# A change to a kernel

A Trainium2 kernel in raw Bass. Each change is traced through the code before it is run; then its result is given, and at the end why.

## The inputs

From the reference program:

~~~python
D_MODEL = 1024
BATCH = 1
SEQ = 256
DEPTH = 1
CTX_LEN = 256
GRID_W = 64
D_MIX = 1024
HEAD_DIM = 64
N_Q_HEADS = 8
N_KV_HEADS = 2
Q_PER_KV = N_Q_HEADS // N_KV_HEADS
D_ATTN = N_Q_HEADS * HEAD_DIM
D_KV = N_KV_HEADS * HEAD_DIM
N_GM_GROUPS = 8
GM_GROUP_DIM = 64
D_GM = N_GM_GROUPS * GM_GROUP_DIM
CHUNK = 128
Q_BLOCK = 128
D_IN = D_ATTN + 2 * D_KV + 2 * D_GM
ROPE_THETA = 10000.0
N_EXPERTS = 16
CAPACITY_FACTOR = 2
EXPERT_FF = 2048
EPS = 1e-6
DEPTH_2 = 2
QBLOCK = 128
WINDOW = 128
MLA_HEADS = D_MODEL // 128
MLA_Q_RANK = D_MODEL // 4
MLA_KV_RANK = D_MODEL // 8
MLA_NOPE = 64
MLA_ROPE = 32
MLA_V = 64
SWA_HEADS = D_MODEL // 128
SWA_KV_HEADS = SWA_HEADS // 4
SWA_HEAD_DIM = 64
FOX_HEADS = D_MODEL // 64
FOX_HEAD_DIM = 64
FOX_WIDTH = FOX_HEADS * FOX_HEAD_DIM
FORGET_BIAS_INIT = 2.0
EVEN_WIDTH = MLA_HEADS * MLA_V + SWA_HEADS * SWA_HEAD_DIM
ODD_SPLITS = (FOX_WIDTH, FOX_WIDTH, FOX_WIDTH, FOX_HEADS, FOX_WIDTH)
N_EVEN = (DEPTH_2 + 1) // 2
def setup_inputs(seed=0):
    out = dict(first_inputs(seed))
    for name, value in second_inputs(seed + 1).items():
        if name != "x":
            out[name + "_2"] = value
    return out
def setup_inputs(seed=0):
    import zlib
    import numpy as np
    out = dict(_drawn_inputs(seed))
    spreads = {}
    factors = {'q_gain': 8.0,
     'k_gain': 8.0,
     'v_gain': 3.978,
     'b_s': 4.162,
     'e_g_in_2': 3.283,
     'e_g_q_a_2': 8.0,
     'e_g_kv_a_2': 5.902,
     'e_sinks_2': 16.164,
     'o_g_in_2': 8.0,
     'o_b_f_2': 8.0}
    for name, (base, spread) in spreads.items():
        noise = np.random.default_rng([zlib.crc32(name.encode()), seed]).standard_normal(out[name].shape)
        drawn = base * np.exp(spread * noise) if base else spread * noise
        out[name] = __import__('jax').numpy.asarray(drawn.astype(out[name].dtype))
    for name, factor in factors.items():
        out[name] = (out[name] * factor).astype(out[name].dtype)
    return out
~~~

## The kernel

This version passes the check below. Parts that the changes do not touch are left out, as marked.

~~~python
from contextlib import ExitStack
import numpy as np
import concourse.bass as bass
from concourse import mybir
F32 = mybir.dt.float32
I32 = mybir.dt.int32
F32R = mybir.dt.float32r
ACT = mybir.ActivationFunctionType
ALU = mybir.AluOpType
AX = mybir.AxisListType
P = 128
D = 1024
T = 256
# ... lines 14 to 24 left out
S_RT, S_QG, S_KG, S_SINK, S_BF, S_WR, S_WF, S_END = np.cumsum([K_END, 107, 64, 64, 8, 16, 128, 128]).tolist()
# ... lines 26 to 54 left out
    def take(self, *args, **kw):
        return self
# ... lines 57 to 62 left out
    def mark(self, *names):
        self.n += 1
        for name in names:
            self.events[name] = (self.sem, self.n)
        return self.sem, 1
    def wait_ge(self, *names):
        for name in names:
            if name is None:
                continue
            sem, value = self.events.get(name, (None, 0)) if isinstance(self.e, Blank) else self.events[name]
            if self.passed.get(id(sem), 0) < value:
                self.passed[id(sem)] = value
                self.e.wait_ge(sem, value)
    def settle(self, instruction, *names):
        instruction.then_inc(*self.mark(*names))
        self.passed[id(self.sem)] = self.n
        self.e.wait_ge(self.sem, self.n)
class Banks:
    def __init__(self):
        self.of, self.was = {}, {}
        self.reset()
    def reset(self):
        self.turn, self.held, self.tenant = {}, set(), {}
    def take(self, key, group, hold=False):
        i = self.turn.get(group, 0)
        while group[i % len(group)] in self.held:
            i += 1
        self.turn[group] = i + 1
        b = group[i % len(group)]
        self.of[key] = b
        self.was[key] = ("out", self.tenant[b]) if b in self.tenant else None
        self.tenant[b] = key
        if hold:
            self.held.add(b)
        return b
# ... lines 98 to 102 left out
def body(ctx, nc, A, kin, out):
# ... lines 104 to 109 left out
    banks = Banks()
# ... lines 111 to 113 left out
    PS = ctx.enter_context(nc.psum_tensor("PS", [P, 8, 512], F32))
    def sb(name, *shape, dt=F32):
        return ctx.enter_context(nc.sbuf_tensor(name, [P, *shape], dt))
    KC = sb("KC", S_END)
    ident = KC[:, K_ID:K_ID + 128]
    tri = KC[:, K_TRI:K_TRI + 128]
    cmask = KC[:, K_CM:K_CM + 256]
# ... lines 121 to 127 left out
    X = sb("X", 2, D)
# ... lines 129 to 132 left out
    sinkb = KC[:, S_SINK:S_SINK + 8]
    bfb = KC[:, S_BF:S_BF + 16]
    bst = SG[:, 1, 0:512].rearrange("p (m i) -> p m i", m=4)
    XT = X[:].rearrange("p t (k q) -> p (t k) q", k=4)
    RT = KC[:, S_RT:S_RT + 107]
# ... lines 138 to 145 left out
    S = sb("S", SC)
# ... lines 147 to 149 left out
    def reg(off, *shape, of=S):
        n = int(np.prod(shape))
        assert off + n <= SC, (off, n)
        v = of[:, off:off + n]
        if len(shape) > 1:
            names = "abcd"[:len(shape)]
            v = v.rearrange("p (" + " ".join(names) + ") -> p " + " ".join(names),
                            **{k: s for k, s in zip(names, shape)})
        return v
    stn = [0]
    def col(n=1):
        stn[0] += n
        assert stn[0] <= 500
        return st[:, stn[0] - n:stn[0]]
# ... lines 164 to 169 left out
    ALL6 = (0, 1, 2, 3, 4, 5)
# ... lines 171 to 176 left out
    place, hilo, unit_sem, unit_of = {}, {}, {}, []
# ... lines 178 to 180 left out
    def unit(key, src, k, w, slot, hslot=None, off=0, hoff=0, share=None):
# ... lines 182 to 196 left out
        place[key] = view(ring[:, slot, :] if slot < NSLOT else reg(LENT[slot], SLOT), off, k, w)
# ... lines 198 to 233 left out
    for n, (key, w) in enumerate(later):
# ... lines 235 to 238 left out
    def used(key):
        return None if key is None else ("used", key)
# ... lines 241 to 244 left out
    c_gmix, c_gffn, c_ge, c_go = [RT[:, 8 * i:8 * i + 8] for i in (2, 3, 4, 5)]
    c_bmod, c_qa, c_kva, c_gf = RT[:, 48:96], RT[:, 96:98], RT[:, 98:99], RT[:, 99:107]
    XC = reg(6144, 2, D)
# ... lines 248 to 265 left out
    QN = reg(6144, 2, 512)
# ... lines 267 to 277 left out
    mx1, nm1, sm1 = col(16), col(16), col(16)
# ... lines 279 to 286 left out
    part = reg(13832, 256)
# ... lines 288 to 296 left out
    BIA = reg(14336, 8, 256)
# ... lines 298 to 325 left out
    HE = (regr(4096, 8, 256), extra(0, 8))
# ... lines 327 to 338 left out
    QK = reg(2048, 2, 8, 96)
    KM = reg(8192, 2, 8, 96)
    VM = reg(9728, 2, 8, 64)
    QMT = reg(10752, 8, 256)
# ... lines 343 to 350 stand in the diff
    KQR = regr(15488, 16)
    rs4 = col(2)
    HO = (regr(0, 8, 256), extra(0, 8))
    fl = col(32).rearrange("p (t h) -> p t h", t=2)
    F1, F2, F3, F4, F5 = [reg(14336 + 32 * i, 2, 16) for i in range(5)]
    QF = reg(2048, 8, 256)
# ... lines 357 to 363 stand in the diff
    def products(key, h, kk, wc, hc, swap=False):
        wh, wl = [w[:, kk, wc] for w in hilo[key]]
        hh, hl = h[0][:, kk, hc], h[1][:, kk, hc]
        return [(wh, hh), (wl, hh), (wh, hl)] if swap else [(hh, wh), (hh, wl), (hl, wh)]
    def out_of(i):
        return ("out", i)
    def hi_piece(act, key, c):
        hi, dst = hilo[key][0], place[key]
        step = max(1, hi.shape[1] // 4)
        act.wait_ge(("load", key))
        if hi_before[key] is not None and hi_before[key] != key:
            act.wait_ge(used(hi_before[key]))
        act.e.activation(hi[:, c:c + step, :], dst[:, c:c + step, :], ACT.Copy).then_inc(*act.mark(("hi", key, c)))
    def lo_piece(lane, key, c):
# ... lines 378 to 385 stand in the diff
    def hi_all(act, key):
        for c in pieces_of(key):
            hi_piece(act, key, c)
    def lo_all(lane, key):
        for c in pieces_of(key):
            lo_piece(lane, key, c)
    def transposes(pe, key, group, pieces, parts=P):
        b = banks.take(key, group)
        pe.wait_ge(banks.was[key])
        for i, in_ in enumerate(pieces):
            t = pe.e.transpose(PS[0:parts, b, 128 * i:128 * i + 128], in_, ident)
        t.then_inc(*pe.mark(key))
    def project(pe, key, ukey, h, tile, width, ks=range(8), o=0, final=False, first=()):
        b = banks.take(key, ALL6)
        pe.wait_ge(banks.was[key])
        for k in ks:
            pe.wait_ge(("split", ukey, k), first[k] if first else None)
            for n, (l_, r_) in enumerate(products(ukey, h, k, slice(o, o + width), slice(128 * tile, 128 * tile + 128))):
                m = pe.e.matmul(PS[:, b, 0:width], l_, r_, start=(k == ks[0] and n == 0), stop=(k == ks[-1] and n == 2))
        m.then_inc(*pe.mark(key, *([used(ukey)] if final else [])))
    def straight(pe, key, ukey, h, n2, final=False, ks=range(8), first=None):
        b = banks.take(key, ALL6)
        pe.wait_ge(banks.was[key])
        for nn in range(2):
            n = 2 * n2 + nn
            for k in ks:
                pe.wait_ge(("split", ukey, k), (first, k) if first else None)
                for m_, (l_, r_) in enumerate(products(ukey, h, k, slice(128 * n, 128 * n + 128), slice(0, 256), swap=True)):
                    m = pe.e.matmul(PS[:, b, 256 * nn:256 * nn + 256], l_, r_, start=(k == ks[0] and m_ == 0),
                                    stop=(k == ks[-1] and m_ == 2))
        m.then_inc(*pe.mark(key, *([used(ukey)] if final else [])))
    def copy_out(lane, key, dst, src, *names):
        if lane.name == "dve":
            lane.e.tensor_copy(dst, src).then_inc(*lane.mark(out_of(key), *names))
        else:
            lane.e.activation(dst, src, ACT.Copy).then_inc(*lane.mark(out_of(key), *names))
# ... lines 422 to 425 left out
    def rope(dve, name, dst1, dst2, x1, x2, c1, s2, s1, c2, tmp):
# ... lines 427 to 431 left out
        dve.e.tensor_tensor(dst1, dst1, tmp[0], ALU.subtract)
        dve.wait_ge((name, "d"))
# ... lines 434 to 443 stand in the diff
            nk = 128 * (i + 1)
            per = 512 // nk
            base = 8 * part if isinstance(part, int) else 0
            for h0 in range(base, base + 8, 2 * per):
                steps.append(dict(part=part, i=i, nk=nk, bank=m, first=h0 == base, last=h0 + 2 * per == base + 8,
                                  heads=[list(range(h0 + r, h0 + r + 2 * per, 2)) for r in range(2)]))
# ... lines 450 to 455 stand in the diff
        q = 2 * n + r - number
        return (a, "pv", q // 2, q % 2) if q >= 0 else None
    def columns(step, r, per_row):
        hs = step["heads"][r]
        return slice(per_row * step["i"] + hs[0], per_row * step["i"] + hs[-1] + 1, 2)
# ... lines 461 to 463 left out
    def values_flipped(pe, a, step, n, pt, number, value):
# ... lines 465 to 470 left out
        if step["first"]:
            pe.wait_ge(banks.was[o])
        nt = step["nk"] // 128
        for hh in range(len(step["heads"][0])):
            for s in range(nt):
                c = 128 * (nt * hh + s)
                for r in range(2):
                    h = step["heads"][r][hh]
                    m = pe.e.matmul(PS[64 * (h % 2):64 * (h % 2) + 64, b, 128 * (h % 8 // 2):128 * (h % 8 // 2) + 128],
                                    value(s, h), pt[(2 * n + r) % number][:, c:c + 128], start=s == 0, stop=s == nt - 1)
# ... lines 481 to 512 stand in the diff
        t.then_inc(*act.mark((a, "e", n, r)))
    def divide(dve, a, step, n, r, p, sm, cols, sinks=False):
        nk = step["nk"]
        dve.wait_ge((a, "e", n, r))
        if sinks:
            dve.settle(dve.e.tensor_tensor(sm[:, cols], sm[:, cols], esk[:, cols], ALU.add))
        dve.settle(dve.e.reciprocal(sm[:, cols], sm[:, cols]))
        for q in range(len(step["heads"][r])):
            c = slice(q * nk, q * nk + nk)
            i_ = cols.start + q * cols.step
            t = dve.e.tensor_scalar(p[:, c], p[:, c], sm[:, i_:i_ + 1], None, ALU.mult)
        t.then_inc(*dve.mark((a, "p", n, r)))
# ... lines 525 to 533 left out
        half = step["part"] if a == "o" else int(step["part"] == "swa")
# ... lines 535 to 537 left out
        hi, lo = [d[:, 4 * half:4 * half + 4, c] for d in dst]
# ... lines 539 to 550 left out
        for half in halves:
# ... lines 552 to 571 left out
    def gate_act(act, a, halves, splits):
        more = [(u, c) for u in splits for c in pieces_of(u)]
        for x, half in enumerate(halves):
            for y in range(8):
                n2, q = y // 4, y % 4
                if q == 3:
                    act.wait_ge(("gpre", a, half, n2))
                    d = SGT[:, 4 * half + 2 * n2:4 * half + 2 * n2 + 2, :]
                    v = PS[:, banks.of["gates", a, half, n2], :].rearrange("p (n t) -> p n t", n=2)
                    act.e.activation(v, d, ACT.Tanh, scale=0.5).then_inc(*act.mark(("tanh", a, half, n2)))
                if x == 1 and y < 4:
                    hi_piece(act, *more[y])
                yield
        for u, c in more[4:]:
            hi_piece(act, u, c)
            yield
    def gate_dve(dve, a, halves, late):
        for half in halves:
            for y in range(8):
                n2, q = y // 4, y % 4
                if q == 3:
                    dve.wait_ge(("gates", a, half, n2), ("rb", a))
                    v = PS[:, banks.of["gates", a, half, n2], :].rearrange("p (n t) -> p n t", n=2)
                    d = SGT[:, 4 * half + 2 * n2:4 * half + 2 * n2 + 2, :]
                    dve.e.tensor_tensor(d, v, bc(RB[:, 0, :], [P, 2, 256], 1), ALU.mult).then_inc(
                        *dve.mark(("gpre", a, half, n2)))
                    late.append((half, n2))
                yield
    def gate_finish(dve, a, late):
        while late:
            half, n2 = late.pop()
            key = ("gates", a, half, n2)
            dve.wait_ge(("tanh", a, half, n2))
            v = PS[:, banks.of[key], :].rearrange("p (n t) -> p n t", n=2)
            d = SGT[:, 4 * half + 2 * n2:4 * half + 2 * n2 + 2, :]
            dve.e.scalar_tensor_tensor(out=d, in0=v, scalar=1.0, in1=d, op0=ALU.add, op1=ALU.mult).then_inc(
                *dve.mark(("gate", a, half, n2), out_of(key)))
    def turn(side):
        next(side, None)
    def rest(side):
        for _ in side:
# ... lines 613 to 625 left out
        for key, src in unit_of:
# ... lines 627 to 629 left out
    def pe_program(pe):
# ... lines 631 to 686 left out
        for n2 in range(2):
# ... lines 688 to 750 left out
        side = beside()
# ... lines 752 to 799 left out
        for n2 in range(4):
# ... lines 801 to 925 left out
        for n2 in range(2):
# ... lines 927 to 940 left out
        pe.wait_ge(banks.was["vst"])
# ... lines 942 to 944 left out
        m.then_inc(*pe.mark("vst", used(("e", "kvs"))))
# ... lines 946 to 950 left out
        transposes(pe, "vs", ALL6, [VST[:, 128 * i:128 * i + 128] for i in range(2)])
        for i in range(2):
# ... lines 953 to 965 stand in the diff
                for r in range(2):
                    banks.take(("e", "s", n, r), ALL6)
                for r in range(2):
                    pe.wait_ge(banks.was["e", "s", n, r])
                if step["part"] == "swa":
                    pe.wait_ge(out_of(("qst", 0)), out_of(("qst", 1)), out_of("kst"))
                else:
                    pe.wait_ge(*[out_of((name, hp)) for name in ("QMT", "KMT") for hp in range(4)])
                for hh in range(len(step["heads"][0])):
                    for r in range(2):
                        h, b, c = step["heads"][r][hh], banks.of["e", "s", n, r], hh * nk
                        if step["part"] == "swa":
                            m = pe.e.matmul(PS[:, b, c:c + nk], QST[64 * r:64 * r + 64, h // 2, 128 * i:128 * i + 128],
                                            KST[64 * r:64 * r + 64, h // 4, 0:nk], start=True, stop=True)
                        else:
# ... lines 981 to 995 stand in the diff
                    values_flipped(pe, "e", A2[n - 1], n - 1, A2_PT, 2,
                                   lambda s, h: VS[:, s, 64 * (h // 4):64 * (h // 4) + 64])
                else:
                    pe.wait_ge(out_of(("kvup", 1, 1)))
# ... lines 1000 to 1010 stand in the diff
        pe.wait_ge(banks.was["ms4"], "sq4")
# ... lines 1012 to 1017 left out
        for n2 in range(2):
            straight(pe, ("q1", n2), ("o", "q1"), HO, n2, final=n2 == 1)
        for n2 in range(2):
# ... lines 1021 to 1025 left out
        pe.e.matmul(PS[:, b, 16:32], ones, F1[:, 0, :], start=False, stop=True).then_inc(*pe.mark("cumulated"))
        b = banks.take("flT", ALL6)
        pe.wait_ge(banks.was["flT"], out_of("cumulated"))
        for i in range(2):
            m = pe.e.transpose(PS[0:16, b, 128 * i:128 * i + 128], fl[:, i, :], ident)
        m.then_inc(*pe.mark("flT"))
        for n2 in range(2):
            straight(pe, ("k1", n2), ("o", "k1"), HO, n2, final=n2 == 1)
        for h in range(2):
            for i in range(2):
                project(pe, ("vf", h, i), ("o", f"v{h}"), HO, i, 512, final=i == 1)
# ... lines 1037 to 1046 stand in the diff
                for r in range(2):
                    banks.take(("o", "s", n, r), ALL6)
                for r in range(2):
                    pe.wait_ge(banks.was["o", "s", n, r])
                for hh in range(len(step["heads"][0])):
                    for r in range(2):
                        h, b, c, r0 = step["heads"][r][hh], banks.of["o", "s", n, r], hh * nk, 64 * r
                        pe.e.matmul(PS[:, b, c:c + nk], QF[r0:r0 + 64, h // 2, 128 * i:128 * i + 128],
                                    KF[r0:r0 + 64, h // 2, 0:nk], start=True, stop=False)
# ... lines 1056 to 1062 stand in the diff
                    pe.wait_ge(("o", "p", n - 1, r))
                    transposes(pe, ("o", "t", n - 1, r), ALL6,
# ... lines 1065 to 1079 stand in the diff
        for m_ in range(2):
            for q in range(4):
# ... lines 1082 to 1085 left out
        m.then_inc(*pe.mark((key, "part")))
        b2 = banks.take(key, ALL6)
        pe.wait_ge(banks.was[key], out_of((key, "part")))
# ... lines 1089 to 1091 left out
    def dve_program(dve):
# ... lines 1093 to 1259 left out
        side = beside()
        def maxima(n):
            i, hn = A1[n]
            for g in range(2):
# ... lines 1264 to 1267 left out
                dve.e.tensor_scalar(nm1[:, c], mx1[:, c], -0.125, None, ALU.mult).then_inc(*dve.mark((1, "nm", n, g)))
        maxima(0)
        for n in range(9):
            if n:
# ... lines 1272 to 1278 stand in the diff
                    idx = 8 * i + 4 * g + hn
                    c = slice(idx, idx + 1)
                    dve.wait_ge((1, "e", n, g))
# ... lines 1282 to 1287 stand in the diff
        rest(side)
        outputs_low(1)
        lo_piece(dve, ("out1", 1), 2)
        dve.stage("router")
        for n2 in range(1, 4):
            x1_add(n2, True)
        dve.wait_ge("shift")
        copy_out(dve, "shift", bbs, PS[:, banks.of["shift"], 0:16])
        for n2 in range(4):
# ... lines 1297 to 1362 left out
            dve.settle(dve.e.tensor_scalar(EQ[m], PS[:, banks.of["row", e_], 0:256], slotc, None, ALU.is_equal))
            if e_ >= 2:
                dve.wait_ge(("scatter", e_ - 2))
            dve.e.tensor_tensor(GT[m], PS[:, banks.of["row", e_], 256:512], EQ[m], ALU.mult).then_inc(
                *dve.mark(("gt", e_), out_of(("row", e_))))
# ... lines 1368 to 1418 left out
        for n2 in range(2):
# ... lines 1420 to 1442 left out
        for i in range(2):
            for o, w, h0, hn in ((0, 480, 0, 5), (480, 288, 5, 3)):
# ... lines 1445 to 1447 left out
                dve.wait_ge(("qk", i, o))
# ... lines 1449 to 1454 left out
        dve.e.tensor_tensor(QK[:, :, :, 80:96], QK[:, :, :, 80:96], qt2[1], ALU.add).then_inc(*dve.mark("qk"))
        for i in range(2):
            dve.wait_ge("kp")
# ... lines 1458 to 1463 stand in the diff
            turn(side)
        for dst, name in ((QMT, "QMT"), (KMT, "KMT")):
            for hp in (1, 3):
# ... lines 1467 to 1498 stand in the diff
        rest(side)
        gate_finish(dve, "e", late)
        gated(dve, None, "e", A2[-1], OT, ("product", "low"))
        def residual(name, i, h):
            c = slice(512 * h, 512 * h + 512)
            dve.wait_ge((name, h, i))
            dve.e.tensor_tensor(X[:, i, c], PS[:, banks.of[name, h, i], :], X[:, i, c], ALU.add).then_inc(
                *dve.mark(out_of((name, h, i))))
        def x3_add(n2, half):
            key = ("out2", n2, half)
            dve.wait_ge(key, "x2" if half else ("x3a", n2))
            v = XT[:, 2 * n2:2 * n2 + 2, :]
# ... lines 1511 to 1527 stand in the diff
        dve.e.tensor_scalar(rs4, PS[:, banks.of["ms4"], 0:2], EPS, None, ALU.add).then_inc(*dve.mark("ms4 eps", out_of("ms4")))
# ... lines 1529 to 1533 left out
        for n2 in range(2):
            straight_out("q0", n2, QF[:, 0:4, :], "o")
        dve.wait_ge(("forget", "part"))
# ... lines 1537 to 1557 left out
        for n2 in range(2):
            straight_out("q1", n2, QF[:, 4:8, :], "o")
        lo_all(dve, ("o", "k1"))
        for n2 in range(2):
# ... lines 1562 to 1566 left out
            dve.settle(dve.e.tensor_scalar(NC_[r:r + 16], PS[0:16, banks.of["flT"], 0:256], -8.0, None, ALU.mult))
            t = dve.e.scalar_tensor_tensor(out=NC_[r + 32:r + 48], in0=PS[0:16, banks.of["flT"], 0:256], scalar=-8.0,
                                           in1=NC_[0:16].bitcast(F32), op0=ALU.mult, op1=ALU.subtract)
        t.then_inc(*dve.mark(out_of("flT")))
        lo_all(dve, ("o", "v0"))
        for n2 in range(2):
            straight_out("k1", n2, KF[:, 4:8, :], "o")
        lo_all(dve, ("o", "v1"))
        for h in range(2):
# ... lines 1576 to 1578 left out
            lo_all(dve, ("o", f"g{h}"))
# ... lines 1580 to 1610 stand in the diff
        rest(side)
        gate_finish(dve, "o", late)
# ... lines 1613 to 1627 stand in the diff
    MAG = 12582912.0
    PI_ = 3.1415925
    def angles(dve):
# ... lines 1631 to 1637 left out
        for n, (quarter, shift) in enumerate(((0.25, float(np.pi / 2)), (0.0, 0.0))):
            r_ = rcs[:, n, :, :]
# ... lines 1640 to 1648 left out
    def act_program(act):
# ... lines 1650 to 1658 left out
        def mod_row(g, before=None):
# ... lines 1660 to 1687 left out
        for n2 in range(2):
# ... lines 1689 to 1724 left out
        side = beside()
# ... lines 1726 to 1748 left out
        for n2 in range(4):
            act.wait_ge(("x1", n2), ("sqa", 2) if n2 == 3 else None)
            dst = sqa if n2 == 0 else sq2[(n2 - 1) % 2]
            act.e.activation(dst.rearrange("p (k t) -> p k t", k=2), XT[:, 2 * n2:2 * n2 + 2, :], ACT.Square,
                             scale=float(D) ** -0.5).then_inc(*act.mark(("sq", n2)))
# ... lines 1754 to 1760 left out
        for i in range(2):
# ... lines 1762 to 1774 stand in the diff
            act.wait_ge(("xe", q, 0))
            for k in range(4):
                t = act.e.activation(expert_rows(k, e0, e1), PS[:, banks.of["xe", q, 0], w * k:w * k + w], ACT.Identity,
                                     bias=ab[:, 5, k:k + 1], scale=ab[:, 4, k:k + 1])
# ... lines 1779 to 1818 left out
        for kk in range(3):
            g_ = c_qa[:, kk:kk + 1] if kk < 2 else c_kva
            act.wait_ge(("ct", kk))
            act.e.activation(CT[0][:, kk, :], PS[:, banks.of["ct", kk], 0:256], ACT.Identity, bias=0.0,
                             scale=g_).then_inc(*act.mark(("ct hi", kk)))
        act.wait_ge("vst", ("rcs", 0), ("rcs", 1))
        copy_out(act, "vst", VST, PS[:, banks.of["vst"], 0:256], "vst rows")
        for i in range(2):
            for o, w, h0, hn in ((0, 480, 0, 5), (480, 288, 5, 3)):
                v = PS[:, banks.of["qup", i, o], 0:w].rearrange("p (h d) -> p h d", d=96)
                act.wait_ge(("qup", i, o))
                act.e.activation(QK[:, i, h0:h0 + hn, 0:64], v[:, :, 0:64], ACT.Copy).then_inc(*act.mark(("qk", i, o)))
# ... lines 1831 to 1836 left out
        for i in range(2):
            for o in range(2):
                v = PS[:, banks.of["kvup", i, o], :].rearrange("p (h d) -> p h d", d=128)
                act.wait_ge(("kvup", i, o))
                act.e.activation(KM[:, i, 4 * o:4 * o + 4, 0:64], v[:, :, 0:64], ACT.Copy)
# ... lines 1842 to 1847 stand in the diff
        for dst, name in ((QMT, "QMT"), (KMT, "KMT")):
            for hp in (0, 2):
# ... lines 1850 to 1862 stand in the diff
            exponents_even(n + 1)
# ... lines 1864 to 1872 left out
        act.e.activation(KQR, quarters, ACT.Copy).then_inc(*act.mark("kq"))
        for n2 in range(4):
# ... lines 1875 to 1885 left out
        act.e.activation(F2, F2, ACT.Exp).then_inc(*act.mark("f2 exp"))
# ... lines 1887 to 1891 left out
        for h in range(2):
            act.wait_ge(("vf", h, 0), "rs4")
            act.e.activation(VF[:, 0, 512 * h:512 * h + 512], PS[:, banks.of["vf", h, 0], :], ACT.Copy,
                             scale=rs4[:, 0:1]).then_inc(*act.mark(out_of(("vf", h, 0))))
            hi_all(act, ("o", f"g{h}"))
# ... lines 1897 to 1910 stand in the diff
            exponents_odd(n + 1)
# ... lines 1912 to 1917 left out
        for i in tile_squares(ssf, "out3", 8192, "ssf"):
            act.wait_ge(("result", i))
            act.e.dma_start(out.rearrange("(t p) d -> p t d", p=P)[:, i, :], Y4[:, i, :]).then_inc(sem_of("s_out"), 16)
# ... lines 1921 to 1983 left out
        tile_rstd(rsf, ssf, "rsf", "ssf")
# ... lines 1985 to 2036 left out
SMALL = ["c", "c_ctx", "g_mix", "g_ffn", "e_g_in_2", "o_g_in_2", "b_mod", "e_g_q_a_2", "e_g_kv_a_2", "g_final", "q_gain", "k_gain",
# ... lines 2038 to 2041 left out
    cols = [np.asarray(inputs[n]).reshape(-1, P).T for n in SMALL[:10]]
# ... lines 2043 to 2045 left out
    return np.concatenate(cols, axis=1)
# ... lines 2047 to 2074 left out
~~~

## The check

Each version is built for the chip and then run in the instruction-level simulator with its race detector on. The run must end, and the outputs must be finite and agree with the reference within bounds. A version can fail by a data race, a semaphore race, a deadlock, NaN or inf, wrong values, a read of memory that it has not written, or a refusal by the build. The simulator fills memory that was never written with NaN and refuses most reads of bytes that still belong to an earlier tile.

## Change 1, to the kernel above

~~~diff
--- before.py
+++ after.py
@@ -343,8 +343,8 @@
     KMT = reg(0, 8, 256)
     SGT = SG[:].rearrange("p t (a b) -> p (t a) b", a=4)
     OT = (regr(6144, 8, 256), extra(2048, 8))
-    mx2, nm2, sm2 = [col(16) for _ in range(3)]
-    mx3, nm3, sm3 = mx1, nm1, sm1
+    nm2, sm2 = [col(16) for _ in range(2)]
+    nm3, sm3 = nm1, sm1
     esk = col(16)
     NC_ = regr(14592, 256)
     WFZ = reg(14848, 8, 32)
@@ -357,7 +357,7 @@
     KF = reg(4096, 8, 256)
     VF = reg(6144, 2, D)
     OT3 = (regr(10752, 8, 256), extra(2048, 8))
-    mx4, nm4, sm4 = [reg(15360 + 32 * i, 32) for i in range(3)]
+    nm4, sm4 = [reg(15360 + 32 * i, 32) for i in range(2)]
     g2b = reg(4096, D)
     Y4 = reg(5120, 2, D)
     ssf, rsf = col(4), col(2)
@@ -378,8 +378,13 @@
         hi, lo = hilo[key]
         step = max(1, hi.shape[1] // 4)
         lane.wait_ge(("hi", key, c))
-        lane.e.tensor_tensor(lo[:, c:c + step, :], place[key][:, c:c + step, :], hi[:, c:c + step, :].bitcast(F32),
-                             ALU.subtract).then_inc(*lane.mark(*[("split", key, n) for n in range(c, c + step)]))
+        if lane.name == "pool":
+            parts = [(slice(n, n + 1), slice(o, o + 256)) for n in range(c, c + step) for o in range(0, hi.shape[2], 256)]
+        else:
+            parts = [(slice(c, c + step), slice(0, hi.shape[2]))]
+        for k, w in parts:
+            t = lane.e.tensor_tensor(lo[:, k, w], place[key][:, k, w], hi[:, k, w].bitcast(F32), ALU.subtract)
+        t.then_inc(*lane.mark(*[("split", key, n) for n in range(c, c + step)]))
     def pieces_of(key):
         k = hilo[key][0].shape[1]
         return range(0, k, max(1, k // 4))
@@ -434,10 +439,12 @@
         dve.e.tensor_tensor(dst2, dst2, tmp[1], ALU.add).then_inc(*dve.mark(name))
     A1 = [(i, n) for i in range(2) for n in range(4)]
     GROUPS = ((0, 1), (1, 4), (4, 8), (8, 12), (12, 16))
-    A2_PB = [reg(o, 512) for o in (2048, 2560, 3072, 9216)]
+    A2_PB = [reg(o, 512) for o in (6144, 6656, 3072, 9216, 2048, 2560)]
     A2_PT = [reg(8192, 512), reg(8704, 512)]
     A3_PB = [reg(8192 + 512 * n, 512) for n in range(4)]
     A3_PT = [reg(12800, 512), reg(13312, 512)]
+    def even_p(n, r):
+        return A2_PB[2 * n + r if n < 2 else 2 + (2 * n + r) % 4]
     def steps_of(parts):
         steps = []
         for m, (part, i) in enumerate(parts):
@@ -450,6 +457,8 @@
         return steps
     A2 = steps_of((("swa", 0), ("swa", 1), ("mla", 1), ("mla", 0)))
     A3 = steps_of(((0, 0), (0, 1), (1, 1), (1, 0)))
+    OUT2 = ((1, 0), (1, 1), (0, 0), (0, 1), (1, 2), (0, 2), (1, 3), (0, 3))
+    OUT3 = ((1, 0), (0, 0), (1, 1), (0, 1))
     def p_free(a, n, r):
         return (a, "t", n - 2, r) if n >= 2 else None
     def pt_free(a, n, r, number):
@@ -481,32 +490,34 @@
                     if hh == len(step["heads"][0]) - 1 and s == nt - 1:
                         done = [o] if step["last"] and r == 1 else []
                         m.then_inc(*pe.mark((a, "pv", n, r), *done))
-    def largest(dve, a, step, n, r, p, mx, nm, cols, bias, scale, lower=None, shift=None):
+    def largest(dve, a, step, n, r, p, nm, cols, bias, scale, lower=None, shift=None):
         nk = step["nk"]
         b = banks.of[a, "s", n, r]
         dve.wait_ge((a, "s", n, r), p_free(a, n, r))
         for q, h in enumerate(step["heads"][r]):
             c = slice(q * nk, q * nk + nk)
             i_ = cols.start + q * cols.step
-            t = dve.e.tensor_tensor_reduce(p[:, c], PS[:, b, c], bias(h), scale, -3.0e38, ALU.add, ALU.max, mx[:, i_:i_ + 1])
-        dve.settle(t, out_of((a, "s", n, r)))
+            t = dve.e.tensor_tensor_reduce(p[:, c], PS[:, b, c], bias(h), -scale, 3.0e38, ALU.add, ALU.min, nm[:, i_:i_ + 1])
         if lower is not None:
-            dve.settle(dve.e.tensor_tensor(nm[:, cols], mx[:, cols], lower, ALU.max))
-            dve.settle(dve.e.tensor_scalar(nm[:, cols], nm[:, cols], -1.0, None, ALU.mult), (a, "nm", n, r))
+            dve.settle(t, out_of((a, "s", n, r)))
+            dve.settle(dve.e.scalar_tensor_tensor(out=nm[:, cols], in0=lower, scalar=-1.0, in1=nm[:, cols], op0=ALU.mult,
+                                                  op1=ALU.min), (a, "nm", n, r))
             dve.e.tensor_tensor(esk[:, cols], lower, nm[:, cols], ALU.add).then_inc(*dve.mark((a, "sink", n, r)))
         elif shift is not None:
-            dve.settle(dve.e.tensor_tensor(nm[:, cols], mx[:, cols], shift, ALU.add))
-            dve.e.scalar_tensor_tensor(out=nm[:, cols], in0=nm[:, cols], scalar=-1.0, in1=shift, op0=ALU.mult,
+            dve.settle(t, out_of((a, "s", n, r)))
+            dve.settle(dve.e.scalar_tensor_tensor(out=nm[:, cols], in0=nm[:, cols], scalar=1.0, in1=shift, op0=ALU.mult,
+                                                  op1=ALU.subtract))
+            dve.e.scalar_tensor_tensor(out=nm[:, cols], in0=nm[:, cols], scalar=1.0, in1=shift, op0=ALU.mult,
                                        op1=ALU.add).then_inc(*dve.mark((a, "nm", n, r)))
         else:
-            dve.e.tensor_scalar(nm[:, cols], mx[:, cols], -1.0, None, ALU.mult).then_inc(*dve.mark((a, "nm", n, r)))
+            t.then_inc(*dve.mark(out_of((a, "s", n, r)), (a, "nm", n, r)))
     def exponents(act, a, step, n, r, p, nm, sm, cols, sinks=False):
         nk = step["nk"]
         act.wait_ge((a, "nm", n, r))
         for q in range(len(step["heads"][r])):
             c = slice(q * nk, q * nk + nk)
             i_ = cols.start + q * cols.step
-            t = act.e.activation(p[:, c], p[:, c], ACT.Exp, bias=nm[:, i_:i_ + 1], accum_out=sm[:, i_:i_ + 1])
+            t = act.e.activation(p[:, c], p[:, c], ACT.Exp, bias=nm[:, i_:i_ + 1], scale=-1.0, accum_out=sm[:, i_:i_ + 1])
         if sinks:
             act.wait_ge((a, "sink", n, r))
             t = act.e.activation(esk[:, cols], esk[:, cols], ACT.Exp)
@@ -953,13 +964,6 @@
             for o in range(2):
                 project(pe, ("kvup", i, o), ("kvup",), (CT[0][:, 2:3, :], CT[1][:, 2:3, :]), i, 512, ks=range(1), o=512 * o,
                         final=i == 1 and o == 1)
-        side = gate_matmuls(pe, "e", (1, 0), HE)
-        for _ in range(4):
-            turn(side)
-        for src, name in ((QK, "QMT"), (KM, "KMT")):
-            pe.wait_ge("qk" if name == "QMT" else "km")
-            for hp in range(4):
-                transposes(pe, (name, hp), ALL6, [src[:, i, 2 * hp + hh, :] for hh in range(2) for i in range(2)], parts=96)
         def scores_even(n):
             if n < len(A2):
                 step, i, nk = A2[n], A2[n]["i"], A2[n]["nk"]
@@ -981,15 +985,28 @@
                             m = pe.e.matmul(PS[:, b, c:c + nk], QMT[0:96, h, 128 * i:128 * i + 128], KMT[0:96, h, 0:nk],
                                             start=True, stop=True)
                         score_mark(pe, m, "e", n, r, hh == len(step["heads"][0]) - 1)
+        def out2_part(half, n2):
+            pe.wait_ge(*[("e", "done", m_) for m_ in ((0, 1) if half else (2, 3))])
+            straight(pe, ("out2", n2, half), ("out2", n2 // 2), OT, n2 % 2, final=half == 0 and n2 % 2 == 1,
+                     ks=range(4 * half, 4 * half + 4))
         scores_even(0)
+        side = gate_matmuls(pe, "e", (1, 0), HE)
+        for _ in range(4):
+            turn(side)
+        for src, name in ((QK, "QMT"), (KM, "KMT")):
+            pe.wait_ge("qk" if name == "QMT" else "km")
+            for hp in range(4):
+                transposes(pe, (name, hp), ALL6, [src[:, i, 2 * hp + hh, :] for hh in range(2) for i in range(2)], parts=96)
         for n in range(len(A2) + 1):
             if n:
                 for r in range(2):
                     pe.wait_ge(("e", "p", n - 1, r))
                     transposes(pe, ("e", "t", n - 1, r), ALL6,
-                               [A2_PB[(2 * (n - 1) + r) % 4][:, 128 * s:128 * s + 128] for s in range(4)])
+                               [even_p(n - 1, r)[:, 128 * s:128 * s + 128] for s in range(4)])
             scores_even(n + 1)
             turn(side)
+            if n == len(A2):
+                out2_part(*OUT2[0])
             if n:
                 if A2[n - 1]["part"] == "swa":
                     pe.wait_ge(out_of("vs"))
@@ -1000,11 +1017,8 @@
                     values_flipped(pe, "e", A2[n - 1], n - 1, A2_PT, 2, lambda s, h: VM[:, s, h, :])
             turn(side)
         rest(side)
-        for half in (1, 0):
-            pe.wait_ge(*[("e", "done", m_) for m_ in ((0, 1) if half else (2, 3))])
-            for n2 in range(4):
-                straight(pe, ("out2", n2, half), ("out2", n2 // 2), OT, n2 % 2, final=half == 0 and n2 % 2 == 1,
-                         ks=range(4 * half, 4 * half + 4))
+        for half, n2 in OUT2[1:]:
+            out2_part(half, n2)
         pe.stage("odd")
         straight(pe, ("q0", 0), ("o", "q0"), HO, 0, first="ho")
         b = banks.take("ms4", ALL6)
@@ -1037,10 +1051,6 @@
         for i in range(2):
             for h in range(2):
                 transposes(pe, ("x3t", i, h), ALL6, [XT[:, 4 * h + k, 128 * i:128 * i + 128] for k in range(4)])
-        side = gate_matmuls(pe, "o", (0, 1), HO)
-        for _ in range(4):
-            turn(side)
-        pe.wait_ge(*[out_of((nm, n2)) for nm in ("q0", "q1", "k0", "k1") for n2 in range(2)], out_of("flT"), "kq")
         def scores_odd(n):
             if n < len(A3):
                 step, i, nk = A3[n], A3[n]["i"], A3[n]["nk"]
@@ -1056,7 +1066,22 @@
                         m = pe.e.matmul(PS[:, b, c:c + nk], KQR[r0:r0 + 48, h:h + 1].to_broadcast([48, 128]),
                                         NC_[r0:r0 + 48, 0:nk], start=False, stop=True)
                         score_mark(pe, m, "o", n, r, hh == len(step["heads"][0]) - 1)
+        def out3_part(i, h, ks):
+            key, ukey = ("out3", h, i), ("out3", h)
+            if ks[0] == 0:
+                banks.take(key, ALL6)
+                pe.wait_ge(banks.was[key])
+            for k in ks:
+                pe.wait_ge(("split", ukey, k), ("o", "done", (1 if i else 0) if k < 4 else (2 if i else 3)))
+                for n, (l_, r_) in enumerate(products(ukey, OT3, k, slice(0, 512), slice(128 * i, 128 * i + 128))):
+                    m = pe.e.matmul(PS[:, banks.of[key], :], l_, r_, start=(k == 0 and n == 0), stop=(k == 7 and n == 2))
+            if ks[-1] == 7:
+                m.then_inc(*pe.mark(key, *([used(ukey)] if i == 0 else [])))
+        pe.wait_ge(*[out_of((nm, n2)) for nm in ("q0", "q1", "k0", "k1") for n2 in range(2)], out_of("flT"), "kq")
         scores_odd(0)
+        side = gate_matmuls(pe, "o", (0, 1), HO)
+        for _ in range(4):
+            turn(side)
         for n in range(len(A3) + 1):
             if n:
                 for r in range(2):
@@ -1065,15 +1090,16 @@
                                [A3_PB[(2 * (n - 1) + r) % 4][:, 128 * s:128 * s + 128] for s in range(4)])
             scores_odd(n + 1)
             turn(side)
+            if n == len(A3):
+                out3_part(*OUT3[0], range(4))
             if n:
                 pe.wait_ge(*[out_of(("vf", h, i)) for h in range(2) for i in range(2)])
                 values_flipped(pe, "o", A3[n - 1], n - 1, A3_PT, 2, lambda s, h: VF[:, s, 64 * h:64 * h + 64])
             turn(side)
         rest(side)
-        for i in (1, 0):
-            for h in range(2):
-                project(pe, ("out3", h, i), ("out3", h), OT3, i, 512, final=i == 0,
-                        first=[("o", "done", 1 if i else 0)] * 4 + [("o", "done", 2 if i else 3)] * 4)
+        out3_part(*OUT3[0], range(4, 8))
+        for i, h in OUT3[1:]:
+            out3_part(i, h, range(8))
     def by_quarters(pe, key, lr, first):
         b = banks.take((key, "part"), ALL6)
         pe.wait_ge(banks.was[key, "part"], *first)
@@ -1272,7 +1298,6 @@
                 probabilities_out(dve, n - 1, 1)
             if n + 1 < 8:
                 maxima(n + 1)
-            turn(side)
             if n < 8:
                 i, hn = A1[n]
                 for g in range(2):
@@ -1282,6 +1307,7 @@
                     dve.settle(dve.e.reciprocal(sm1[:, c], sm1[:, c]))
                     p = PB[(2 * n + g) % 4]
                     dve.e.tensor_scalar(p, p, sm1[:, c], None, ALU.mult).then_inc(*dve.mark((1, "p", n, g)))
+            turn(side)
             turn(side)
             if n == 5:
                 outputs_low(0)
@@ -1458,6 +1484,25 @@
             t = dve.e.tensor_copy(KM[:, i, :, 64:96], bc(KP[:, i, :], [P, 8, 32], 1))
         dve.wait_ge(out_of(("kvup", 1, 1)))
         t.then_inc(*dve.mark("km"))
+        def largest_even(n):
+            if n < len(A2):
+                step, nk = A2[n], A2[n]["nk"]
+                for r in range(2):
+                    hs, p = step["heads"][r], even_p(n, r)
+                    if step["part"] == "mla":
+                        largest(dve, "e", step, n, r, p, nm2, columns(step, r, 8), lambda h: cmask[:, 256 - nk:256],
+                                96.0 ** -0.5)
+                    else:
+                        largest(dve, "e", step, n, r, p, nm3, columns(step, r, 8), lambda h: BIA[:, h, 256 - nk:256],
+                                0.125, lower=sinkb[:, hs[0]:hs[-1] + 1:2])
+        def divide_even(n):
+            if n < len(A2):
+                for r in range(2):
+                    divide(dve, "e", A2[n], n, r, even_p(n, r), sm2 if A2[n]["part"] == "mla" else sm3,
+                           columns(A2[n], r, 8), sinks=A2[n]["part"] == "swa")
+        dve.wait_ge("bias")
+        largest_even(0)
+        divide_even(0)
         late = []
         side = gate_dve(dve, "e", (1, 0), late)
         for _ in range(4):
@@ -1467,32 +1512,18 @@
                 dve.wait_ge((name, hp), "qk", out_of(("kvup", 1, 1)), "km")
                 copy_out(dve, (name, hp), dst[0:96, 2 * hp:2 * hp + 2, :],
                          PS[0:96, banks.of[name, hp], :].rearrange("p (h t) -> p h t", h=2))
-        dve.wait_ge(*[out_of((name, hp)) for name in ("QMT", "KMT") for hp in range(4)], "bias")
-        def largest_even(n):
-            if n < len(A2):
-                step, nk = A2[n], A2[n]["nk"]
-                for r in range(2):
-                    hs, p = step["heads"][r], A2_PB[(2 * n + r) % 4]
-                    if step["part"] == "mla":
-                        largest(dve, "e", step, n, r, p, mx2, nm2, columns(step, r, 8), lambda h: cmask[:, 256 - nk:256],
-                                96.0 ** -0.5)
-                    else:
-                        largest(dve, "e", step, n, r, p, mx3, nm3, columns(step, r, 8), lambda h: BIA[:, h, 256 - nk:256],
-                                0.125, lower=sinkb[:, hs[0]:hs[-1] + 1:2])
-        largest_even(0)
+        dve.wait_ge(*[out_of((name, hp)) for name in ("QMT", "KMT") for hp in range(4)])
         for n in range(len(A2) + 1):
-            gate_finish(dve, "e", late)
             if n:
                 turned_out(dve, "e", n - 1, 1, A2_PT, 2)
             largest_even(n + 1)
+            if n:
+                divide_even(n)
+            gate_finish(dve, "e", late)
             turn(side)
             ended = A2[n - 2] if n >= 2 and A2[n - 2]["last"] else None
             if ended:
                 gated(dve, None, "e", ended, OT, ("product",))
-            if n < len(A2):
-                for r in range(2):
-                    divide(dve, "e", A2[n], n, r, A2_PB[(2 * n + r) % 4], sm2 if A2[n]["part"] == "mla" else sm3,
-                           columns(A2[n], r, 8), sinks=A2[n]["part"] == "swa")
             turn(side)
             if ended:
                 gated(dve, None, "e", ended, OT, ("low",))
@@ -1511,17 +1542,17 @@
             dve.e.tensor_tensor(v, v, PS[:, banks.of[key], :].rearrange("p (n t) -> p n t", n=2), ALU.add).then_inc(
                 *dve.mark(("x3a" if half else "x3", n2), out_of(key)))
         lo_all(dve, ("out2", 1))
-        for n2 in range(4):
-            x3_add(n2, 1)
-        lo_all(dve, ("o", "q0"))
         dve.stage("odd")
-        for n2 in range(4):
-            x3_add(n2, 0)
-            for k in (2 * n2, 2 * n2 + 1):
-                dve.wait_ge(("ho hi", k), ("x3", n2))
-                dve.e.scalar_tensor_tensor(out=HO[1][:, k, :], in0=XT[:, k, :], scalar=c_go[:, k:k + 1],
-                                           in1=HO[0][:, k, :].bitcast(F32), op0=ALU.mult,
-                                           op1=ALU.subtract).then_inc(*dve.mark(("ho", k)))
+        for half, n2 in OUT2:
+            x3_add(n2, half)
+            if half == 0:
+                for k in (2 * n2, 2 * n2 + 1):
+                    dve.wait_ge(("ho hi", k), ("x3", n2))
+                    dve.e.scalar_tensor_tensor(out=HO[1][:, k, :], in0=XT[:, k, :], scalar=c_go[:, k:k + 1],
+                                               in1=HO[0][:, k, :].bitcast(F32), op0=ALU.mult,
+                                               op1=ALU.subtract).then_inc(*dve.mark(("ho", k)))
+                if n2 == 1:
+                    lo_all(dve, ("o", "q0"))
         dve.wait_ge(*[("sq3", n2) for n2 in range(4)])
         dve.e.tensor_reduce(sq4, sqs.rearrange("p c (r t) -> p t c r", r=2), AX.XY, ALU.add).then_inc(*dve.mark("sq4"))
         dve.wait_ge("ms4")
@@ -1580,31 +1611,35 @@
         dve.wait_ge(*[("x3t", i, h) for i in range(2) for h in range(2)])
         for i in range(2):
             copy_out(dve, ("x3t", i, 1), X[:, i, 512:1024], PS[:, banks.of["x3t", i, 1], :])
-        late = []
-        side = gate_dve(dve, "o", (0, 1), late)
-        for _ in range(4):
-            turn(side)
-        dve.wait_ge(out_of("cumulated"))
         def largest_odd(n):
             if n < len(A3):
                 step, nk = A3[n], A3[n]["nk"]
                 for r in range(2):
                     hs = step["heads"][r]
-                    largest(dve, "o", step, n, r, A3_PB[(2 * n + r) % 4], mx4, nm4, columns(step, r, 16),
+                    largest(dve, "o", step, n, r, A3_PB[(2 * n + r) % 4], nm4, columns(step, r, 16),
                             lambda h: cmask[:, 256 - nk:256], 0.125, shift=fl[:, step["i"], hs[0]:hs[-1] + 1:2])
+        def divide_odd(n):
+            if n < len(A3):
+                for r in range(2):
+                    divide(dve, "o", A3[n], n, r, A3_PB[(2 * n + r) % 4], sm4, columns(A3[n], r, 16))
+        dve.wait_ge(out_of("cumulated"))
         largest_odd(0)
+        divide_odd(0)
+        late = []
+        side = gate_dve(dve, "o", (0, 1), late)
+        for _ in range(4):
+            turn(side)
         for n in range(len(A3) + 1):
-            gate_finish(dve, "o", late)
             if n:
                 turned_out(dve, "o", n - 1, 1, A3_PT, 2)
             largest_odd(n + 1)
+            if n:
+                divide_odd(n)
+            gate_finish(dve, "o", late)
             turn(side)
             ended = A3[n - 2] if n >= 2 and A3[n - 2]["last"] else None
             if ended:
                 gated(dve, None, "o", ended, OT3, ("product",))
-            if n < len(A3):
-                for r in range(2):
-                    divide(dve, "o", A3[n], n, r, A3_PB[(2 * n + r) % 4], sm4, columns(A3[n], r, 16))
             turn(side)
             if ended:
                 gated(dve, None, "o", ended, OT3, ("low",))
@@ -1613,15 +1648,15 @@
         gated(dve, None, "o", A3[-1], OT3, ("product", "low"))
         lo_all(dve, ("out3", 1))
         dve.wait_ge(("load", "g_final_2"))
-        for i in (1, 0):
-            for h in range(2):
-                c = slice(512 * h, 512 * h + 512)
-                dve.wait_ge(out_of(("x3t", i, h)))
-                residual("out3", i, h)
-                dve.wait_ge(out_of(("out3", h, i)))
-                dve.e.tensor_tensor(Y4[:, i, c], X[:, i, c], g2b[:, c], ALU.mult).then_inc(*dve.mark(("y4", i, h)))
-            dve.wait_ge(("rsf", i), ("y4", i, 1))
-            dve.e.tensor_scalar(Y4[:, i, :], Y4[:, i, :], rsf[:, i:i + 1], None, ALU.mult).then_inc(*dve.mark(("result", i)))
+        for i, h in OUT3:
+            c = slice(512 * h, 512 * h + 512)
+            dve.wait_ge(out_of(("x3t", i, h)))
+            residual("out3", i, h)
+            dve.wait_ge(out_of(("out3", h, i)))
+            dve.e.tensor_tensor(Y4[:, i, c], X[:, i, c], g2b[:, c], ALU.mult).then_inc(*dve.mark(("y4", i, h)))
+            if h:
+                dve.wait_ge(("rsf", i), ("y4", i, 1))
+                dve.e.tensor_scalar(Y4[:, i, :], Y4[:, i, :], rsf[:, i:i + 1], None, ALU.mult).then_inc(*dve.mark(("result", i)))
     C1 = 6.28125
     C2 = float(np.float32(np.float32((2 * np.pi - C1) * 2 ** 20).round() / 2 ** 20))
     C3 = float(np.float32(2 * np.pi - C1 - C2))
@@ -1762,13 +1797,13 @@
             act.wait_ge(("x1t", i, 1))
             copy_out(act, ("x1t", i, 1), SG[:, i, 512:1024], PS[:, banks.of["x1t", i, 1], :])
         def tile_squares(ss_, name, off, mark):
-            for i in (1, 0):
-                for h in range(2):
-                    act.wait_ge(out_of((name, h, i)))
-                    act.settle(act.e.activation(reg(off, 512), X[:, i, 512 * h:512 * h + 512], ACT.Square,
-                                                scale=float(D) ** -0.5, accum_out=ss_[:, 2 * i + h:2 * i + h + 1]),
-                               *([(mark, i)] if h else []))
-                yield i
+            for i, h in OUT3:
+                act.wait_ge(out_of((name, h, i)))
+                act.settle(act.e.activation(reg(off, 512), X[:, i, 512 * h:512 * h + 512], ACT.Square,
+                                            scale=float(D) ** -0.5, accum_out=ss_[:, 2 * i + h:2 * i + h + 1]),
+                           *([(mark, i)] if h else []))
+                if h:
+                    yield i
         def gathered(q):
             e0, e1 = GROUPS[q]
             w = 32 * (e1 - e0)
@@ -1842,6 +1877,13 @@
                 act.e.activation(VM[:, i, 4 * o:4 * o + 4, :], v[:, :, 64:128], ACT.Copy).then_inc(
                     *act.mark(out_of(("kvup", i, o))))
         hi_all(act, ("e", "g0"))
+        def exponents_even(n):
+            if n < len(A2):
+                swa = A2[n]["part"] == "swa"
+                for r in range(2):
+                    exponents(act, "e", A2[n], n, r, even_p(n, r), nm3 if swa else nm2, sm3 if swa else sm2,
+                              columns(A2[n], r, 8), sinks=swa)
+        exponents_even(0)
         side = gate_act(act, "e", (1, 0), (("out2", 0), ("out2", 1)))
         for _ in range(4):
             turn(side)
@@ -1850,13 +1892,6 @@
                 act.wait_ge((name, hp), "qk", out_of(("kvup", 1, 1)), "km")
                 copy_out(act, (name, hp), dst[0:96, 2 * hp:2 * hp + 2, :],
                          PS[0:96, banks.of[name, hp], :].rearrange("p (h t) -> p h t", h=2))
-        def exponents_even(n):
-            if n < len(A2):
-                swa = A2[n]["part"] == "swa"
-                for r in range(2):
-                    exponents(act, "e", A2[n], n, r, A2_PB[(2 * n + r) % 4], nm3 if swa else nm2, sm3 if swa else sm2,
-                              columns(A2[n], r, 8), sinks=swa)
-        exponents_even(0)
         for n in range(len(A2) + 1):
             if n:
                 turned_out(act, "e", n - 1, 0, A2_PT, 2)
@@ -1897,14 +1932,14 @@
         act.wait_ge(*[("x3t", i, h) for i in range(2) for h in range(2)])
         for i in range(2):
             copy_out(act, ("x3t", i, 0), X[:, i, 0:512], PS[:, banks.of["x3t", i, 0], :])
-        side = gate_act(act, "o", (0, 1), (("out3", 0), ("out3", 1)))
-        for _ in range(4):
-            turn(side)
         def exponents_odd(n):
             if n < len(A3):
                 for r in range(2):
                     exponents(act, "o", A3[n], n, r, A3_PB[(2 * n + r) % 4], nm4, sm4, columns(A3[n], r, 16))
         exponents_odd(0)
+        side = gate_act(act, "o", (0, 1), (("out3", 0), ("out3", 1)))
+        for _ in range(4):
+            turn(side)
         for n in range(len(A3) + 1):
             if n:
                 turned_out(act, "o", n - 1, 0, A3_PT, 2)
~~~

### Trace

1. Hunks in diff order.
- mx2, mx3 and mx4 go. `nm4, sm4` move to S 15360 and 15392.
- `lo_piece` is cut into `[P, 256]` parts on "pool".
- `A2_PB` grows to six buffers at 6144, 6656, 3072, 9216, 2048 and 2560, indexed by the new `even_p`.
- `OUT2` and `OUT3` give output orders.
- `largest` computes the negated maximum straight into nm. `exponents` uses `scale=-1.0`.
- PE: `scores_even(0)` and `scores_odd(0)` move before the gates and the QMT/KMT transposes. One out2 and half an out3 piece move inside the loops.
- DVE, attention 1: one `turn(side)` moves later.
- DVE, even and odd: step 0 is done before the gates. In the loops `largest(n+1)` now precedes `divide(n)`.
- x3, result and squares loops follow `OUT2` and `OUT3`. ACT: `exponents(0)` moves earlier.

2. Column removal. `nm2, sm2` take 32 columns in place of 48, and no printed line still reads mx2, mx3 or mx4. `nm4` covers 15360..15392 and `sm4` 15392..15424, below `KQR` at 15488. This closes.

3. `lo_piece` on pool. The increment sits only on the last part, and it marks all of `("split", key, n)`. Does one increment cover the earlier parts? The Trainium skill says consecutive Pool instructions are no barrier between the cores, but each core takes its own 16 partitions in order, and completion needs all eight cores. Each part covers the same partitions, so the last completion implies the earlier ones. All operands are in SBUF, so no PSUM rule applies.

4. Sign algebra in `largest`. With `-scale` and `ALU.min`, p holds the negated scaled score and nm the negated maximum. `activation(... bias=nm, scale=-1.0)` gives exp(score − max). The sink branch takes min(−lower, nm), which is −max(lower, mx), and `esk = lower + nm` is as before. The shift branch does (nm − shift) + shift, which equals the old −(mx + shift) + shift, rounding included. In the plain branch `t.then_inc` marks both names on the last head. Earlier heads are in the same DVE queue, strict FIFO, and the consumer on ACT waits for the last. This closes.

5. Step list for `A2`. For i=0, nk=128, per=4: one step per part. For i=1, nk=256, per=2: two steps. So n=0 is swa 0, n=1 and 2 are swa 1, n=3 and 4 are mla 1, n=5 is mla 0. Six steps in all.

6. `even_p` by hand, r=0 and 1:
- n=0: indices 0, 1: 6144, 6656.
- n=1: indices 2, 3: 3072, 9216.
- n=2: 2 + (4+r) % 4 = 2, 3: 3072, 9216.
- n=3: 2 + (6+r) % 4 = 4, 5: 2048, 2560.
- n=4: 2, 3. n=5: 4, 5.
Steps 1 and 2 share both buffers. From n=2 on the alternation is by two, but the hand-over from n=1 to n=2 reuses the buffers after one step. Is that reuse guarded?

7. The guard is `p_free`: `return (a, "t", n - 2, r) if n >= 2 else None`. For n=2 it names `("e", "t", 0, r)`, the transposes that read 6144 and 6656, not the ones that read 3072 and 9216 (`("e", "t", 1, r)`). So it does not protect the buffers of step 1.

8. Does queue order or another wait protect them? DVE, loop trip n=0: `largest_even(1)` writes 3072 and 9216 and marks `("e","nm",1,r)`. Trip n=1: `turned_out(dve, "e", 0, 1, ...)`, then `largest_even(2)`, and only then `divide_even(1)`. The first wait of DVE on `("e","e",1,r)` is inside that `divide`. ACT issues `exponents_even(1)` in its trip n=0, reading and rewriting 3072 and 9216 in place after nm of step 1.

9. Could `("e","s",2,r)` carry an order from ACT? PE's trip n=1 waits `("e","p",0,r)`, transposes step 0, then does `scores_even(2)`; its bank waits are releases of earlier tenants. The release of step 1's scores is marked by DVE in `largest`. `turned_out(dve, ...)` handles r=1 of step 0's transposes. `gate_finish` in trip 0 waits for the tanh of (1, 0), which ACT runs in the four turns ahead of `exponents_even(1)`. Side turns in trip 0 are y=4 and 5, with no tanh wait. The body of `turned_out` and the gate banks are partly left out, but ACT's own `turned_out` for step 0 comes in its trip n=1, after `exponents_even(1)`. A PSUM bank freed by that copy would be needed later, not by step 2, since PE issues `scores_even(2)` straight after the step 0 transposes; six rotating banks give s2 tenants from before those transposes (t0 takes two banks, s2 the next two). Nothing printed orders ACT's step 1 exponents ahead of DVE's step 2 write.

10. Even with a lucky schedule, `divide_even(1)` multiplies after step 2's negated scores have replaced step 1's probabilities, and ACT's exponents for step 2 touch the same bytes beside that divide. PE then transposes the mixture. So values for step 1 are spoiled too, but the unordered DVE write against ACT access comes first.

11. Remaining places. Does step 0 at 6144 meet QN or OT? `scores_even(0)` waits for `out_of(("qst", 0))` and `out_of(("qst", 1))`, which follow the matmuls feeding QST; OT is first written by `gated` at trip 3, after step 0's transposes. The odd buffers still cycle by four with `(2 * n + r) % 4`, so `largest_odd(n+1)` writes the other pair than `divide_odd(n)`, and `("o","t",n-2,r)` matches. `out3_part` splits one accumulation into k 0..3 and 4..7 with `start` only at k=0; other banks may be written between, and the bank counter would need six takes to come round, while `values_flipped` and the gates take few. `OUT3` yields at h=1 for i=1, then i=0, matching the marks.

12. Forecast: the negated-minimum rewrite and the reordering close on the printed lines. The fault is the buffer shared by even steps 1 and 2: DVE's `tensor_tensor_reduce` into 3072 and 9216 has no wait on ACT's in-place exponents of step 1. It is present on every schedule, and the race detector is expected to report it before wrong values are compared.

Verdict before the run: it fails with a data race (chance of passing: 4 in 100).

### Result

The version failed with a data race.

~~~text
RaceCondition: Single-core race (core 0)
WRITE(S) without proper synchronization with prior op WRITE(S) which is Activation instruction #223, but this WRITE is only synchronized with Activation instructions through #222.
Prior Instruction I-7429 : ACT Activation wait:S[s_dve_even]>=69 out=[dt.float32@S_set+3072:[[16384, 128], [1, 256]], dt.float32@st_set+100:[[500, 128], [1, 1]]] in=[dt.float32@S_set+3072:[[16384, 128], [1, 256]], dt.float32@st_set+84:[[500, 128], [1, 1]], -1, 0] func=ActivationFunctionType.Exp 
Current Instruction I-6486 : DVE TENSOR_TENSOR_REDUCE_ADD_MIN wait:S[s_pe_even]>=36 out=[dt.float32@S_set+3072:[[16384, 128], [1, 256]], dt.float32@st_set+88:[[500, 128], [1, 1]]] in=[dt.float32@PS_set+2560:[[4096, 128], [1, 256]], dt.float32@S_set+15360:[[16384, 128], [1, 256]], 300000000000000000000000000000000000000, -0.125] isa_opcode=174 verify=True op_name=TENSOR_TENSOR_REDUCE_ADD_MIN rd1_en=True subdim=0 shape=CustomDveShape.TTSS imm2=0.0 row=2 perf_max=0 stateful=False 
~~~

## Trying a fix

Step 8 found it: Activation I-7429 is step 1's in-place Exp at S 3072 (bias column st 84); DVE I-6486 is step 2's `largest` write (st 88). `even_p` must alternate from step 1: index pairs 2, 3 then 4, 5, matching `p_free`. The odd index already alternates.

~~~diff
--- before.py
+++ after.py
@@ -445,5 +445,5 @@
     A3_PT = [reg(12800, 512), reg(13312, 512)]
     def even_p(n, r):
-        return A2_PB[2 * n + r if n < 2 else 2 + (2 * n + r) % 4]
+        return A2_PB[r if n == 0 else 2 + (2 * n - 2 + r) % 4]
     def steps_of(parts):
         steps = []
~~~

Steps 1, 3 and 5 now use 3072 and 9216, steps 2 and 4 use 2048 and 2560, as before the change; step 0 keeps 6144 and 6656. Each reuse is two steps apart, so the transposes named by `p_free` guard it. No space or semaphore count changes. The remaining risk is a fault hidden until now in the later moved parts, `out2_part`, `out3_part` or the odd step 0, whose surroundings are partly left out. Chance of passing: 85 in 100.

The patched version passed the check.

The pass confirms that the repaired rotation clears the race and that no further fault was hidden behind it in this check; the patched version was not run on a chip. It does not test each moved part alone. The patch cures the fault: it adds no wait, gives up no part of the change, and keeps all six buffers and the early step 0. The printed lines show no second place to mend.

## Why change 1 failed

The deciding rule, from the code, is that the reuse distance must be no shorter than the one the guard covers: `(a, "t", n - 2, r)` guards a pair that comes back two or more steps later.

Before the change, the four buffers indexed by `(2 * n + r) % 4` kept that distance for every step, so `largest(n + 1)` could run ahead of `divide(n)`.

A chip would be harmed (not run): engines are unsynchronized without semaphores, as the Trainium skill states, and by DVE program order `divide_even(1)` would scale bytes that step 2's `largest` has already overwritten.

The trace in hindsight. Steps 6 to 8 decided it, and they hold. The message bears out step 9's finding that nothing ordered ACT's step 1 exponents ahead of the write.

Step 1 is false in "`largest(n+1)` now precedes `divide(n)`": the earlier loop already called it first.

Step 11 is false in "first written by `gated` at trip 3": step 0 has `last` true, so `ended` is set at n=2. That write goes to the swa half, from 7168, so the conclusion stands.

Step 9's tenants and step 11's "take few" rested partly on left-out lines. Step 11 named no second fault, and the patched version passed without one showing.

To carry over. When a change reindexes rotating buffers, list the buffer of every step, above all where a special first case hands over to the modulo, and check that each reuse is at least as far apart as the step named in its wait.
